# A change to a kernel

A Trainium2 kernel in Tile. Each change is traced through the code before it is run; then its result is given, and at the end why.

## The inputs

From the reference program:

~~~python
D_MODEL = 2048
BATCH = 1
SEQ = 256
DEPTH = 2
HEAD_DIM = 128
ATTN_WIDTH = D_MODEL // 2
N_Q_HEADS = ATTN_WIDTH // HEAD_DIM
N_KV_HEADS = N_Q_HEADS // 4
KV_WIDTH = N_KV_HEADS * HEAD_DIM
CONV_WIDTH = D_MODEL // 4
CONV_KERNEL = 31
SGU_WIDTH = D_MODEL // 4
SGU_HEAD_DIM = 128
SGU_HEADS = SGU_WIDTH // SGU_HEAD_DIM
CHUNK = 128
MIX_WIDTH = ATTN_WIDTH + CONV_WIDTH + SGU_WIDTH
IN_WIDTH = ATTN_WIDTH + 2 * KV_WIDTH + 2 * CONV_WIDTH + 2 * SGU_WIDTH
WINDOW = 128
BLOCK = 128
ROPE_THETA = 500000.0
ROT_DIM = HEAD_DIM // 4
D_FF = ((8 * D_MODEL // 3 + 255) // 256) * 256
EPS = 1e-6
kernel_name = "hybrid_parallel_groups_encoder"
_first_inputs = setup_inputs
_narrow_inputs = setup_inputs
~~~

The reference program's inputs, by name, type and shape:

~~~text
x: float32 [1, 256, 2048]
mix_norm_g: float32 [2, 2048]
w_in: float32 [2, 2048, 3584]
sink: float32 [2, 8]
conv_dw_w: float32 [2, 31, 512]
conv_dw_b: float32 [2, 512]
conv_ln_g: float32 [2, 512]
conv_ln_b: float32 [2, 512]
sgu_ln_g: float32 [2, 512]
sgu_ln_b: float32 [2, 512]
sgu_w: float32 [2, 4, 128, 128]
sgu_b: float32 [2, 4, 128]
w_out: float32 [2, 2048, 2048]
ffn_norm_g: float32 [2, 2048]
w_gate: float32 [2, 2048, 5632]
w_up: float32 [2, 2048, 5632]
w_down: float32 [2, 5632, 2048]
final_norm_g: float32 [2048]
~~~

## The kernel

This version passes the check below.

~~~python
import math
from contextlib import ExitStack
import numpy as np
import concourse.bass as bass
import concourse.tile as tile
from concourse import mybir
from concourse._compat import with_exitstack
F32 = mybir.dt.float32
F32R = mybir.dt.float32r
AF = mybir.ActivationFunctionType
ALU = mybir.AluOpType
AX = mybir.AxisListType
PSUM = bass.MemoryType.PSUM
P = 128
D = 2048
S = 256
DEPTH = 2
KT = D // P
NQ, NKV = 8, 2
FF = 5632
FT = FF // P
TAPS = 31
HALO = TAPS // 2
EPS = 1e-6
NEG = -3.0e38
SCALE = 1.0 / math.sqrt(128.0)
CH = 2048
HC = CH // 2
OFF_Q, OFF_K, OFF_V, OFF_CA, OFF_CG, OFF_U, OFF_VS = 0, 1024, 1280, 1536, 2048, 2560, 3072
MIX_FIRST = [0, 1, 2, 3, 4, 5, 6, 7, 12, 13, 14, 15]
MIX_CONV = [8, 9, 10, 11]
N_EARLY = 8
CONV_LATER = 1200
OUT_REST = [(late, m) for i in range(8) for late, m in ((0, 8 + i), (1, i))]
THIRDS = [(0, 16), (16, 16), (32, 12)]
C_G1, C_G2, C_GF = 0, 32, 64
C_L = 80
L_W, L_B, L_CG, L_CB, L_SINK, L_N = 0, 124, 128, 132, 136, 144
C_N = C_L + DEPTH * L_N
T_ID, T_MASK, T_COS, T_SIN, T_N = 0, 128, 640, 896, 1152
class Weights:
    AHEAD = 3
    def __init__(self, nc, w, raw_pool, split_pool):
        self.nc, self.w = nc, w
        self.n = w.shape[0]
        self.raw_pool, self.split_pool = raw_pool, split_pool
        self.raw, self.parts = {}, {}
        self.loaded = self.split_done = 0
        self.cur, self.off = -1, HC
    def load(self, pieces=1):
        i = self.loaded
        if i >= self.n:
            return
        t = self.raw_pool.tile([P, CH], F32, tag="raw", name=f"raw{i}")
        for k in range(pieces):
            c = slice(k * CH // pieces, (k + 1) * CH // pieces)
            self.nc.sync.dma_start(t[:, c], self.w[i, :, c])
        self.raw[i] = t
        self.loaded += 1
    def split(self, pieces=1):
        i = self.split_done
        if i >= 2 * self.n:
            return
        r = self.raw[i // 2][:, i % 2 * HC:(i % 2 + 1) * HC]
        h = self.split_pool.tile([P, HC], F32R, tag="wh", name=f"wh{i}")
        lo = self.split_pool.tile([P, HC], F32R, tag="wl", name=f"wl{i}")
        for k in range(pieces):
            c = slice(k * HC // pieces, (k + 1) * HC // pieces)
            self.nc.scalar.copy(out=h[:, c], in_=r[:, c])
            self.nc.vector.tensor_tensor(
                out=lo[:, c], in0=r[:, c], in1=h[:, c].bitcast(F32), op=ALU.subtract
            )
        self.parts[i] = (h, lo)
        self.split_done += 1
        if i % 2 == 1:
            self.raw.pop(i // 2)
            self.load()
    def take(self, n):
        if self.off == HC:
            self.parts.pop(self.cur, None)
            self.cur += 1
            self.off = 0
            while self.split_done <= min(self.cur + self.AHEAD, 2 * self.n - 1):
                self.split()
        h, lo = self.parts[self.cur]
        c = slice(self.off, self.off + n)
        self.off += n
        return h[:, c], lo[:, c]
@with_exitstack
def encoder_kernel(
    ctx: ExitStack,
    tc: tile.TileContext,
    xT: bass.AP,
    w: bass.AP,
    cst: bass.AP,
    lrow: bass.AP,
    tab: bass.AP,
    out: bass.AP,
):
    nc = tc.nc
    consts = ctx.enter_context(tc.tile_pool(name="consts", bufs=1))
    acts = ctx.enter_context(tc.tile_pool(name="acts", bufs=1))
    raw_pool = ctx.enter_context(tc.tile_pool(name="raw", bufs=3))
    split_pool = ctx.enter_context(tc.tile_pool(name="split", bufs=4))
    tmp = ctx.enter_context(tc.tile_pool(name="tmp", bufs=2))
    ps = ctx.enter_context(tc.tile_pool(name="ps", bufs=4, space=PSUM))
    pm = ctx.enter_context(tc.tile_pool(name="pm", bufs=3, space=PSUM))
    W = Weights(nc, w, raw_pool, split_pool)
    cs = consts.tile([P, C_N], F32, name="cs")
    tb = consts.tile([P, T_N], F32, name="tb")
    ones = consts.tile([P, P], F32, name="ones")
    eps = consts.tile([P, 1], F32, name="eps")
    mhalf = consts.tile([P, 2], F32, name="mhalf")
    zero = consts.tile([P, 1], F32, name="zero")
    nc.vector.memset(ones, 1.0)
    nc.vector.memset(eps, EPS)
    nc.vector.memset(mhalf, -0.5)
    nc.vector.memset(zero, 0.0)
    ident = tb[:, T_ID:T_ID + P]
    x = [acts.tile([P, S], F32, name=f"x{k}") for k in range(KT)]
    xs = [acts.tile([P, 2 * S], F32R, name=f"xs{k}") for k in range(KT)]
    hm = [acts.tile([P, 2, 2 * S], F32R, name=f"hm{k}") for k in range(KT // 2)]
    nc.sync.dma_start(cs, cst)
    nc.sync.dma_start(x[0], xT[:, 0, :])
    nc.sync.dma_start(x[1], xT[:, 1, :])
    W.load(pieces=4)
    for k in range(2, KT):
        nc.sync.dma_start(x[k], xT[:, k, :])
        if k in (5, 11):
            W.load()
    nc.sync.dma_start(tb, tab)
    def lcol(l, c, n=1):
        o = C_L + l * L_N + c
        return cs[:, o:o + n]
    def hm_part(i, part):
        return hm[i // 2][:, i % 2, part * S:(part + 1) * S]
    def hilo(dst_hi, dst_lo, src):
        nc.scalar.copy(out=dst_hi, in_=src)
        nc.vector.tensor_tensor(
            out=dst_lo, in0=src, in1=dst_hi.bitcast(F32), op=ALU.subtract
        )
    class Sums:
        def __init__(self, name):
            self.acc = tmp.tile([P, S], F32, tag="sqacc", name=f"sqacc_{name}")
            self.n = 0
        def add(self, k):
            if self.n == 0:
                nc.scalar.activation(self.acc, x[k], AF.Square)
            else:
                q = tmp.tile([P, S], F32, tag="sq", name="sq")
                nc.scalar.activation(q, x[k], AF.Square)
                nc.vector.tensor_tensor(out=self.acc, in0=self.acc, in1=q, op=ALU.add)
            self.n += 1
    def feed(k, gcol, sums):
        g = cs[:, gcol + k:gcol + k + 1]
        nc.scalar.activation(xs[k][:, :S], x[k], AF.Copy, scale=g)
        nc.vector.scalar_tensor_tensor(
            out=xs[k][:, S:], in0=x[k], scalar=g, in1=xs[k][:, :S].bitcast(F32),
            op0=ALU.mult, op1=ALU.subtract,
        )
        sums.add(k)
    def rstd_col(sq, n, name, own=""):
        pc = pm.tile([P, 512], F32, tag="pm" + own, name=f"pc_{name}", bufs=1 if own else 3)
        for t in range(2):
            nc.tensor.matmul(
                pc[:, t:t + 1], sq[:, t * P:(t + 1) * P], ones[:, 0:1], start=True, stop=True
            )
        c0 = tmp.tile([P, 2], F32, tag="c0" + own, name=f"c0_{name}")
        nc.vector.tensor_scalar(
            out=c0, in0=pc[:, 0:2], scalar1=1.0 / n, scalar2=EPS, op0=ALU.mult, op1=ALU.add
        )
        c1 = tmp.tile([P, 2], F32, tag="c1" + own, name=f"c1_{name}", bufs=3)
        nc.gpsimd.tensor_tensor(out=c1, in0=c0, in1=mhalf, op=ALU.pow)
        dg = tmp.tile([P, 2, P], F32, tag="dg" + own, name=f"dg_{name}", bufs=1)
        for t in range(2):
            nc.vector.tensor_scalar(
                out=dg[:, t, :], in0=ident, scalar1=c1[:, t:t + 1], scalar2=None, op0=ALU.mult
            )
        return c1, dg
    def rstd_bc(dg, name, own=""):
        pb = pm.tile([P, 512], F32, tag="pm" + own, name=f"pb_{name}", bufs=1 if own else 3)
        nc.tensor.matmul(
            pb[:, :S], ones, dg.rearrange("p a b -> p (a b)"), start=True, stop=True
        )
        r = tmp.tile([P, S], F32, tag="rbc" + own, name=f"rbc_{name}", bufs=1 if own else 2)
        nc.scalar.copy(out=r, in_=pb[:, :S])
        return r
    def norm(sums, name):
        col, dg = rstd_col(sums.acc, D, name)
        return col, rstd_bc(dg, name)
    def three(acc, wh, wl, xh, xl, first, last):
        nc.tensor.matmul(acc, wh, xh, start=first, stop=False)
        nc.tensor.matmul(acc, wh, xl, start=False, stop=False)
        nc.tensor.matmul(acc, wl, xh, start=False, stop=last)
    def xs_part(k, part):
        return xs[k][:, part * S:(part + 1) * S]
    def proj(kts, part, g):
        accs = [ps.tile([P, 512], F32, tag="ps", name=f"acc{i}") for i in range(g)]
        for i, k in enumerate(kts):
            wh, wl = W.take(g * P)
            for j in range(g):
                c = slice(j * P, (j + 1) * P)
                three(accs[j][:, :S], wh[:, c], wl[:, c], part(k, 0), part(k, 1),
                      i == 0, i == len(kts) - 1)
        return accs
    def proj_tok(width, g):
        accs = [ps.tile([P, 512], F32, tag="ps", name=f"acct{i}") for i in range(2)]
        for k in range(KT):
            wh, wl = W.take(width)
            for t in range(2):
                xh = xs[k][:, t * P:(t + 1) * P]
                xl = xs[k][:, S + t * P:S + (t + 1) * P]
                a = accs[t][:, :width]
                nc.tensor.matmul(a, xh, wh, start=(k == 0), stop=False)
                nc.tensor.matmul(a, xh, wl, start=False, stop=False)
                nc.tensor.matmul(a, xl, wh, start=False, stop=(k == KT - 1))
        return accs
    SWAP = [i + 16 if i < 16 else i - 16 for i in range(32)]
    def rope(t):
        sw = tmp.tile([32, 2, S], F32, tag="sw", name="sw", bufs=1)
        nc.vector.stream_shuffle(sw, t[:32], SWAP)
        cos = tb[:32, T_COS:T_COS + S].unsqueeze(1).to_broadcast([32, 2, S])
        sin = tb[:32, T_SIN:T_SIN + S].unsqueeze(1).to_broadcast([32, 2, S])
        nc.vector.tensor_tensor(out=sw, in0=sw, in1=sin, op=ALU.mult)
        nc.vector.tensor_tensor(out=t[:32], in0=t[:32], in1=cos, op=ALU.mult)
        nc.vector.tensor_tensor(out=t[:32], in0=t[:32], in1=sw, op=ALU.add)
    def scores(l, p, t, qT, kT, sc):
        g = p // 2
        pS = pm.tile([P, 2, S], F32, tag="pm", name="pS")
        for hh in range(2):
            nc.tensor.matmul(
                pS[:, hh, :], qT[:, hh, t * P:(t + 1) * P], kT[:, g, :], start=True, stop=True
            )
        sm = tmp.tile([P, 2, S + 1], F32, tag="sm", name="sm", bufs=4)
        mask = tb[:, T_MASK + t * S:T_MASK + (t + 1) * S].unsqueeze(1).to_broadcast([P, 2, S])
        nc.vector.scalar_tensor_tensor(
            out=sm[:, :, :S], in0=pS, scalar=sc[:, t:t + 1], in1=mask, op0=ALU.mult, op1=ALU.add
        )
        nc.vector.tensor_copy(sm[:, :, S], lcol(l, L_SINK + 2 * p, 2))
        nm = tmp.tile([P, 2], F32, tag="nm", name="nm", bufs=4)
        nc.vector.tensor_reduce(out=nm, in_=sm, axis=AX.X, op=ALU.max, negate=True)
        den = tmp.tile([P, 2], F32, tag="den", name="den", bufs=4)
        for hh in range(2):
            nc.scalar.activation(
                sm[:, hh, :], sm[:, hh, :], AF.Exp, bias=nm[:, hh:hh + 1],
                accum_out=den[:, hh:hh + 1],
            )
        rd = tmp.tile([P, 2], F32, tag="rd", name="rd", bufs=4)
        nc.vector.reciprocal(rd, den)
        for hh in range(2):
            nc.scalar.activation(
                sm[:, hh, :S], sm[:, hh, :S], AF.Copy, scale=rd[:, hh:hh + 1]
            )
        return sm
    def mix_values(p, t, sm, v):
        g = p // 2
        pT = pm.tile([P, 4, P], F32, tag="pm", name="pT")
        for hh in range(2):
            for kt in range(2):
                nc.tensor.transpose(
                    pT[:, 2 * hh + kt, :], sm[:, hh, kt * P:(kt + 1) * P], ident
                )
        pts = tmp.tile([P, 4, P], F32, tag="pts", name="pts")
        nc.scalar.copy(out=pts, in_=pT)
        po = pm.tile([P, 4, P], F32, tag="pm", name="po")
        for hh in range(2):
            for kt in range(2):
                nc.tensor.matmul(
                    po[:, hh, :], v[:, kt, g * P:(g + 1) * P], pts[:, 2 * hh + kt, :],
                    start=(kt == 0), stop=(kt == 1),
                )
        hilo(
            hm[p][:, :, t * P:(t + 1) * P], hm[p][:, :, S + t * P:S + (t + 1) * P], po[:, :2, :]
        )
    def glu(acc_a, acc_g, bc, cp):
        zg = tmp.tile([P, S], F32, tag="z", name="zg")
        nc.vector.tensor_tensor(out=zg, in0=acc_g[:, :S], in1=bc, op=ALU.mult)
        sg = tmp.tile([P, S], F32, tag="z2", name="sg")
        nc.scalar.activation(sg, zg, AF.Sigmoid)
        za = tmp.tile([P, S], F32, tag="z", name="za")
        nc.vector.tensor_tensor(out=za, in0=acc_a[:, :S], in1=bc, op=ALU.mult)
        nc.vector.tensor_tensor(out=cp[:, HALO:HALO + S], in0=za, in1=sg, op=ALU.mult)
    def conv_pair(l, pair, cpads, ys):
        for t in range(TAPS):
            for c in pair:
                cp, y, wt = cpads[c], ys[c], lcol(l, L_W + c * TAPS + t)
                if t == 0:
                    nc.vector.tensor_scalar(
                        out=y, in0=cp[:, 0:S], scalar1=wt, scalar2=lcol(l, L_B + c),
                        op0=ALU.mult, op1=ALU.add,
                    )
                else:
                    nc.vector.scalar_tensor_tensor(
                        out=y, in0=cp[:, t:t + S], scalar=wt, in1=y,
                        op0=ALU.mult, op1=ALU.add,
                    )
    def conv_norm(l, ys):
        s = tmp.tile([P, S], F32, tag="cs", name="csum", bufs=1)
        nc.vector.tensor_tensor(out=s, in0=ys[0], in1=ys[1], op=ALU.add)
        nc.vector.tensor_tensor(out=s, in0=s, in1=ys[2], op=ALU.add)
        nc.vector.tensor_tensor(out=s, in0=s, in1=ys[3], op=ALU.add)
        pmean = pm.tile([P, 512], F32, tag="pmc", name="pmean", bufs=1)
        nc.tensor.matmul(pmean[:, :S], ones, s, start=True, stop=True)
        mean = tmp.tile([P, S], F32, tag="cz", name="mean", bufs=1)
        nc.scalar.mul(mean, pmean[:, :S], 1.0 / 512)
        s2 = tmp.tile([P, S], F32, tag="cs", name="csq", bufs=1)
        for c in range(4):
            nc.vector.tensor_tensor(out=ys[c], in0=ys[c], in1=mean, op=ALU.subtract)
            if c == 0:
                nc.scalar.activation(s2, ys[c], AF.Square)
            else:
                q = tmp.tile([P, S], F32, tag="csq", name="cq", bufs=1)
                nc.scalar.activation(q, ys[c], AF.Square)
                nc.vector.tensor_tensor(out=s2, in0=s2, in1=q, op=ALU.add)
        _, dg = rstd_col(s2, 512, "cv", "c")
        r = rstd_bc(dg, "cv", "c")
        for c in range(4):
            nc.vector.tensor_tensor(out=ys[c], in0=ys[c], in1=r, op=ALU.mult)
            nc.scalar.activation(
                ys[c], ys[c], AF.Silu, bias=lcol(l, L_CB + c), scale=lcol(l, L_CG + c)
            )
            hilo(hm_part(8 + c, 0), hm_part(8 + c, 1), ys[c])
    def sgu_v(l, t, acc, rc, lr):
        vg = tmp.tile([P, 512], F32, tag="vg", name="vg")
        nc.scalar.activation(vg, acc, AF.Gelu, scale=rc[:, t:t + 1])
        st = tmp.tile([P, 6], F32, tag="bst", name="bst")
        nc.vector.bn_stats(out=st, in_=vg)
        mv = tmp.tile([P, 2], F32, tag="bmv", name="bmv")
        nc.vector.bn_aggr(out=mv, in_=st)
        ve = tmp.tile([P, 1], F32, tag="bve", name="bve")
        nc.vector.tensor_scalar(out=ve, in0=mv[:, 1:2], scalar1=EPS, scalar2=None, op0=ALU.add)
        rs = tmp.tile([P, 1], F32, tag="brs", name="brs")
        nc.gpsimd.tensor_tensor(out=rs, in0=ve, in1=mhalf[:, 0:1], op=ALU.pow)
        nc.vector.scalar_tensor_tensor(
            out=vg, in0=vg, scalar=mv[:, 0:1], in1=lr[:, 0:512], op0=ALU.subtract, op1=ALU.mult
        )
        nc.vector.scalar_tensor_tensor(
            out=vg, in0=vg, scalar=rs, in1=lr[:, 512:1024], op0=ALU.mult, op1=ALU.add
        )
        return vg
    def sgu_mix(vn, lr, spb):
        for h in range(4):
            psp = pm.tile([P, 4, P], F32, tag="pm", name="psp")
            for t in range(2):
                nc.tensor.matmul(
                    psp[:, t, :], vn[t][:, h * P:(h + 1) * P],
                    lr[:, 1536 + h * P:1536 + (h + 1) * P], start=True, stop=True,
                )
            bs = lr[:, 1024 + h * P:1024 + (h + 1) * P].unsqueeze(1).to_broadcast([P, 2, P])
            nc.vector.tensor_tensor(
                out=spb[h].rearrange("p (a b) -> p a b", a=2), in0=psp[:, :2, :], in1=bs,
                op=ALU.add,
            )
    def sgu_u(h, acc, bc, spb):
        z = tmp.tile([P, S], F32, tag="z", name="zu")
        nc.vector.tensor_tensor(out=z, in0=acc[:, :S], in1=bc, op=ALU.mult)
        ug = tmp.tile([P, S], F32, tag="z2", name="ug")
        nc.scalar.activation(ug, z, AF.Gelu)
        m = tmp.tile([P, S], F32, tag="z", name="mu")
        nc.vector.tensor_tensor(out=m, in0=ug, in1=spb[h], op=ALU.mult)
        hilo(hm_part(12 + h, 0), hm_part(12 + h, 1), m)
    W.split(pieces=2)
    sums = Sums("in")
    for k in range(KT):
        feed(k, C_G1, sums)
        if k % 4 == 1 and k < 10:
            W.split()
    for l in range(DEPTH):
        rc, bc = norm(sums, f"a{l}")
        lr = consts.tile([P, 2048], F32, tag="lr", name=f"lr{l}")
        nc.sync.dma_start(lr, lrow[l])
        cpads = [tmp.tile([P, S + 2 * HALO], F32, tag="cpad", name=f"cpad{c}", bufs=4)
                 for c in range(4)]
        ys = [tmp.tile([P, S], F32, tag="cy", name=f"cy{c}", bufs=4) for c in range(4)]
        for c in range(4):
            nc.gpsimd.memset(cpads[c][:, :HALO], 0.0)
            nc.gpsimd.memset(cpads[c][:, HALO + S:], 0.0)
        accs = proj(range(KT), xs_part, 4)
        for c in range(2):
            glu(accs[c], accs[2 + c], bc, cpads[c])
        with tc.high_priority(offset=-CONV_LATER):
            conv_pair(l, (0, 1), cpads, ys)
        sc = tmp.tile([P, 2], F32, tag="sc", name="sc")
        nc.vector.tensor_scalar(out=sc, in0=rc, scalar1=SCALE, scalar2=None, op0=ALU.mult)
        for c in range(2, 4):
            a = proj(range(KT), xs_part, 1)[0]
            g = proj(range(KT), xs_part, 1)[0]
            glu(a, g, bc, cpads[c])
        with tc.high_priority(offset=-CONV_LATER):
            conv_pair(l, (2, 3), cpads, ys)
            conv_norm(l, ys)
        kT = tmp.tile([P, 2, S], F32, tag="kT", name="kT", bufs=1)
        for g in range(2):
            a = proj(range(KT), xs_part, 1)[0]
            nc.vector.tensor_tensor(out=kT[:, g, :], in0=a[:, :S], in1=bc, op=ALU.mult)
        rope(kT)
        v = tmp.tile([P, 2, S], F32, tag="v", name="v", bufs=1)
        va = proj_tok(256, 1)
        for t in range(2):
            nc.scalar.activation(v[:, t, :], va[t][:, :S], AF.Copy, scale=rc[:, t:t + 1])
        before = []
        for p in range(4):
            qT = tmp.tile([P, 2, S], F32, tag="qT", name="qT", bufs=2)
            for hh in range(2):
                a = proj(range(KT), xs_part, 1)[0]
                nc.scalar.copy(out=qT[:, hh, :], in_=a[:, :S])
            rope(qT)
            now = [(p, t, scores(l, p, t, qT, kT, sc), v) for t in range(2)]
            for args in before:
                mix_values(*args)
            before = now
        for args in before:
            mix_values(*args)
        va = proj_tok(512, 1)
        vn = [sgu_v(l, t, va[t], rc, lr) for t in range(2)]
        spb = [tmp.tile([P, S], F32, tag="spb", name=f"spb{h}", bufs=4) for h in range(4)]
        sgu_mix(vn, lr, spb)
        for h in range(4):
            sgu_u(h, proj(range(KT), xs_part, 1)[0], bc, spb)
        sums = Sums(f"f{l}")
        def residual(m, a):
            nc.vector.tensor_tensor(out=x[m], in0=x[m], in1=a[:, :S], op=ALU.add)
        def finish(m, kts):
            residual(m, proj(kts, hm_part, 1)[0])
            feed(m, C_G2 + l * KT, sums)
        for m, a in enumerate(proj(MIX_FIRST, hm_part, 4)):
            residual(m, a)
        for m in range(4, N_EARLY):
            residual(m, proj(MIX_FIRST, hm_part, 1)[0])
        for kind, m in OUT_REST:
            finish(m, MIX_CONV if kind else MIX_FIRST + MIX_CONV)
        _, bc2 = norm(sums, f"b{l}")
        last_layer = l == DEPTH - 1
        sums = Sums(f"n{l}")
        for f0, fn in THIRDS:
            for j in range(fn):
                ag = proj(range(KT), xs_part, 1)[0]
                au = proj(range(KT), xs_part, 1)[0]
                z = tmp.tile([P, S], F32, tag="z", name="zf")
                nc.vector.tensor_tensor(out=z, in0=ag[:, :S], in1=bc2, op=ALU.mult)
                sg = tmp.tile([P, S], F32, tag="z2", name="sf")
                nc.scalar.activation(sg, z, AF.Silu)
                u = tmp.tile([P, S], F32, tag="z", name="uf")
                nc.vector.tensor_tensor(out=u, in0=au[:, :S], in1=bc2, op=ALU.mult)
                h = tmp.tile([P, S], F32, tag="z", name="hf")
                nc.vector.tensor_tensor(out=h, in0=u, in1=sg, op=ALU.mult)
                hilo(hm_part(j, 0), hm_part(j, 1), h)
            for m in range(KT):
                a = proj(range(fn), hm_part, 1)[0]
                nc.vector.tensor_tensor(out=x[m], in0=x[m], in1=a[:, :S], op=ALU.add)
                if f0 + fn == FT:
                    if last_layer:
                        sums.add(m)
                        nc.scalar.activation(
                            x[m], x[m], AF.Copy, scale=cs[:, C_GF + m:C_GF + m + 1]
                        )
                    else:
                        feed(m, C_G1 + (l + 1) * KT, sums)
    _, r = norm(sums, "fin")
    for k in range(KT):
        nc.vector.tensor_tensor(out=x[k], in0=x[k], in1=r, op=ALU.mult)
        nc.sync.dma_start(out[:, k, :], x[k])
def _pack_weights(w_in, w_out, w_gate, w_up, w_down):
    total = DEPTH * (w_in.shape[1] * w_in.shape[2] + D * D + 3 * D * FF)
    chunks = np.empty((total // (P * CH), P, CH), np.float32)
    pos = [0]
    def put(m, kts, col, g):
        n = len(kts) * g
        rows = m.reshape(-1, P, m.shape[1])
        seg = rows[list(kts), :, col:col + g].transpose(1, 0, 2).reshape(P, n)
        done = 0
        while done < n:
            c, o = divmod(pos[0], CH)
            k = min(n - done, CH - o)
            chunks[c, :, o:o + k] = seg[:, done:done + k]
            done += k
            pos[0] += k
    full = range(KT)
    for l in range(DEPTH):
        wi = w_in[l]
        first = np.concatenate(
            [wi[:, OFF_CA:OFF_CA + 256], wi[:, OFF_CG:OFF_CG + 256]], axis=1
        )
        put(first, full, 0, 512)
        for c in range(2, 4):
            put(wi, full, OFF_CA + c * P, P)
            put(wi, full, OFF_CG + c * P, P)
        for g in range(NKV):
            put(wi, full, OFF_K + g * P, P)
        put(wi, full, OFF_V, 256)
        for h in range(NQ):
            put(wi, full, OFF_Q + h * P, P)
        put(wi, full, OFF_VS, 512)
        for h in range(4):
            put(wi, full, OFF_U + h * P, P)
        put(w_out[l], MIX_FIRST, 0, 512)
        for m in range(4, N_EARLY):
            put(w_out[l], MIX_FIRST, m * P, P)
        for late, m in OUT_REST:
            put(w_out[l], MIX_CONV if late else MIX_FIRST + MIX_CONV, m * P, P)
        for f0, fn in THIRDS:
            for j in range(f0, f0 + fn):
                put(w_gate[l], full, j * P, P)
                put(w_up[l], full, j * P, P)
            for m in range(KT):
                put(w_down[l], range(f0, f0 + fn), m * P, P)
    assert pos[0] == chunks.shape[0] * CH
    return chunks
def _tables():
    tab = np.zeros((P, T_N), np.float32)
    tab[:, T_ID:T_ID + P] = np.eye(P, dtype=np.float32)
    q = np.arange(S)[:, None]
    k = np.arange(S)[None, :]
    mask = np.where(np.abs(q - k) <= 128, 0.0, NEG).astype(np.float32)
    tab[:, T_MASK:T_MASK + S] = mask[:P]
    tab[:, T_MASK + S:T_MASK + 2 * S] = mask[P:]
    pos = np.arange(S, dtype=np.float32)
    inv = np.float32(500000.0) ** (-np.arange(0, 32, 2, dtype=np.float32) / np.float32(32))
    ang = inv[:, None].astype(np.float32) * pos[None, :]
    tab[:16, T_COS:T_COS + S] = np.cos(ang)
    tab[16:32, T_COS:T_COS + S] = np.cos(ang)
    tab[:16, T_SIN:T_SIN + S] = -np.sin(ang)
    tab[16:32, T_SIN:T_SIN + S] = np.sin(ang)
    return tab
def _rows(a):
    return np.broadcast_to(a.reshape(1, -1), (P, a.size))
def kernel(**inputs):
    import concourse.bacc as _bacc
    from concourse.bass_utils import run_bass_kernel_spmd as _run
    a = {k: np.asarray(v) for k, v in inputs.items()}
    cst = np.empty((P, C_N), np.float32)
    lrow = np.empty((DEPTH, P, 2048), np.float32)
    cst[:, C_GF:C_GF + KT] = a["final_norm_g"].reshape(KT, P).T
    for l in range(DEPTH):
        cst[:, C_G1 + l * KT:C_G1 + (l + 1) * KT] = a["mix_norm_g"][l].reshape(KT, P).T
        cst[:, C_G2 + l * KT:C_G2 + (l + 1) * KT] = a["ffn_norm_g"][l].reshape(KT, P).T
        o = C_L + l * L_N
        cw = a["conv_dw_w"][l].reshape(TAPS, 4, P).transpose(2, 1, 0)
        cst[:, o + L_W:o + L_W + 4 * TAPS] = cw.reshape(P, 4 * TAPS)
        cst[:, o + L_B:o + L_B + 4] = a["conv_dw_b"][l].reshape(4, P).T
        cst[:, o + L_CG:o + L_CG + 4] = a["conv_ln_g"][l].reshape(4, P).T
        cst[:, o + L_CB:o + L_CB + 4] = a["conv_ln_b"][l].reshape(4, P).T
        cst[:, o + L_SINK:o + L_SINK + 8] = _rows(a["sink"][l])
        lrow[l, :, 0:512] = _rows(a["sgu_ln_g"][l])
        lrow[l, :, 512:1024] = _rows(a["sgu_ln_b"][l])
        lrow[l, :, 1024:1536] = _rows(a["sgu_b"][l])
        lrow[l, :, 1536:2048] = a["sgu_w"][l].transpose(2, 0, 1).reshape(P, 512)
    arrays = {
        "xT": np.ascontiguousarray(a["x"].reshape(S, KT, P).transpose(2, 1, 0)),
        "w": _pack_weights(a["w_in"], a["w_out"], a["w_gate"], a["w_up"], a["w_down"]),
        "cst": cst,
        "lrow": lrow,
        "tab": _tables(),
    }
    nc = _bacc.Bacc("TRN2", target_bir_lowering=False, num_devices=1)
    args = [
        nc.dram_tensor(k, v.shape, mybir.dt.from_np(v.dtype), kind="ExternalInput").ap()
        for k, v in arrays.items()
    ]
    args.append(nc.dram_tensor("out", (P, KT, S), F32, kind="ExternalOutput").ap())
    with tile.TileContext(nc, schedule_with_timeline_sim=True) as tc:
        encoder_kernel(tc, *args)
    r = _run(nc, [arrays], core_ids=[0])
    got = r.results[0]["out"]
    return np.ascontiguousarray(got.transpose(2, 1, 0).reshape(1, S, D))
~~~

## The check

Each version is built for the chip and then run in the instruction-level simulator with its race detector on. The run must end, and the outputs must be finite and agree with the reference within bounds. A version can fail by a data race, a semaphore race, a deadlock, NaN or inf, wrong values, a read of memory that it has not written, or a refusal by the build. The simulator fills memory that was never written with NaN and refuses most reads of bytes that still belong to an earlier tile. Tile gives a tile its slot at its first write; tiles of one tag take their slots in the order in which the code first writes them, while other ready work may be reordered; a deadlock over slots is found when the kernel is built.

## Change 1, to the kernel above

~~~diff
--- before.py
+++ after.py
@@ -117,18 +117,23 @@
     nc.vector.memset(mhalf, -0.5)
     nc.vector.memset(zero, 0.0)
     ident = tb[:, T_ID:T_ID + P]
+    warm = consts.tile([P, 1], F32, name="warm")
+    nc.scalar.activation(warm, zero, AF.Sigmoid)
     x = [acts.tile([P, S], F32, name=f"x{k}") for k in range(KT)]
     xs = [acts.tile([P, 2 * S], F32R, name=f"xs{k}") for k in range(KT)]
     hm = [acts.tile([P, 2, 2 * S], F32R, name=f"hm{k}") for k in range(KT // 2)]
-    nc.sync.dma_start(cs, cst)
+    nc.sync.dma_start(cs[:, :KT], cst[:, :KT])
     nc.sync.dma_start(x[0], xT[:, 0, :])
-    nc.sync.dma_start(x[1], xT[:, 1, :])
     W.load(pieces=4)
-    for k in range(2, KT):
+    for k in range(1, 4):
         nc.sync.dma_start(x[k], xT[:, k, :])
-        if k in (5, 11):
-            W.load()
-    nc.sync.dma_start(tb, tab)
+    W.load(pieces=2)
+    for k in range(4, 8):
+        nc.sync.dma_start(x[k], xT[:, k, :])
+    W.load(pieces=2)
+    nc.sync.dma_start(tb[:, :P], tab[:, :P])
+    for k in range(8, KT):
+        nc.sync.dma_start(x[k], xT[:, k, :])
     def lcol(l, c, n=1):
         o = C_L + l * L_N + c
         return cs[:, o:o + n]
@@ -194,6 +199,28 @@
         nc.tensor.matmul(acc, wl, xh, start=False, stop=last)
     def xs_part(k, part):
         return xs[k][:, part * S:(part + 1) * S]
+    def wide(kts, both):
+        acc = ps.tile([P, 2 * S], F32, tag="ps", name="accw")
+        for i, k in enumerate(kts):
+            wh, wl = W.take(P)
+            xhl = both(k)
+            nc.tensor.matmul(acc, wh, xhl, start=(i == 0), stop=False)
+            nc.tensor.matmul(acc[:, :S], wl, xhl[:, :S], start=False, stop=(i == len(kts) - 1))
+        return acc
+    def scaled(acc, bc):
+        low = tmp.tile([P, S], F32, tag="z2", name="low")
+        nc.scalar.copy(out=low, in_=acc[:, S:])
+        z = tmp.tile([P, S], F32, tag="z", bufs=3, name="zw")
+        nc.vector.tensor_tensor(out=z, in0=acc[:, :S], in1=low, op=ALU.add)
+        nc.vector.tensor_tensor(out=z, in0=z, in1=bc, op=ALU.mult)
+        return z
+    def hm_both(i):
+        return hm[i // 2][:, i % 2, :]
+    def residual(m, acc, halves):
+        for i in range(halves):
+            nc.vector.tensor_tensor(
+                out=x[m], in0=x[m], in1=acc[:, i * S:(i + 1) * S], op=ALU.add
+            )
     def proj(kts, part, g):
         accs = [ps.tile([P, 512], F32, tag="ps", name=f"acc{i}") for i in range(g)]
         for i, k in enumerate(kts):
@@ -273,11 +300,11 @@
             hm[p][:, :, t * P:(t + 1) * P], hm[p][:, :, S + t * P:S + (t + 1) * P], po[:, :2, :]
         )
     def glu(acc_a, acc_g, bc, cp):
-        zg = tmp.tile([P, S], F32, tag="z", name="zg")
+        zg = tmp.tile([P, S], F32, tag="z", bufs=3, name="zg")
         nc.vector.tensor_tensor(out=zg, in0=acc_g[:, :S], in1=bc, op=ALU.mult)
         sg = tmp.tile([P, S], F32, tag="z2", name="sg")
         nc.scalar.activation(sg, zg, AF.Sigmoid)
-        za = tmp.tile([P, S], F32, tag="z", name="za")
+        za = tmp.tile([P, S], F32, tag="z", bufs=3, name="za")
         nc.vector.tensor_tensor(out=za, in0=acc_a[:, :S], in1=bc, op=ALU.mult)
         nc.vector.tensor_tensor(out=cp[:, HALO:HALO + S], in0=za, in1=sg, op=ALU.mult)
     def conv_pair(l, pair, cpads, ys):
@@ -352,23 +379,20 @@
                 op=ALU.add,
             )
     def sgu_u(h, acc, bc, spb):
-        z = tmp.tile([P, S], F32, tag="z", name="zu")
+        z = tmp.tile([P, S], F32, tag="z", bufs=3, name="zu")
         nc.vector.tensor_tensor(out=z, in0=acc[:, :S], in1=bc, op=ALU.mult)
         ug = tmp.tile([P, S], F32, tag="z2", name="ug")
         nc.scalar.activation(ug, z, AF.Gelu)
-        m = tmp.tile([P, S], F32, tag="z", name="mu")
+        m = tmp.tile([P, S], F32, tag="z", bufs=3, name="mu")
         nc.vector.tensor_tensor(out=m, in0=ug, in1=spb[h], op=ALU.mult)
         hilo(hm_part(12 + h, 0), hm_part(12 + h, 1), m)
-    W.split(pieces=2)
     sums = Sums("in")
     for k in range(KT):
         feed(k, C_G1, sums)
-        if k % 4 == 1 and k < 10:
-            W.split()
+        if k % 2 == 0 and k < 8:
+            W.split(pieces=2 if k < 4 else 1)
     for l in range(DEPTH):
         rc, bc = norm(sums, f"a{l}")
-        lr = consts.tile([P, 2048], F32, tag="lr", name=f"lr{l}")
-        nc.sync.dma_start(lr, lrow[l])
         cpads = [tmp.tile([P, S + 2 * HALO], F32, tag="cpad", name=f"cpad{c}", bufs=4)
                  for c in range(4)]
         ys = [tmp.tile([P, S], F32, tag="cy", name=f"cy{c}", bufs=4) for c in range(4)]
@@ -382,6 +406,8 @@
             conv_pair(l, (0, 1), cpads, ys)
         sc = tmp.tile([P, 2], F32, tag="sc", name="sc")
         nc.vector.tensor_scalar(out=sc, in0=rc, scalar1=SCALE, scalar2=None, op0=ALU.mult)
+        if l == 0:
+            nc.sync.dma_start(cs[:, KT:], cst[:, KT:])
         for c in range(2, 4):
             a = proj(range(KT), xs_part, 1)[0]
             g = proj(range(KT), xs_part, 1)[0]
@@ -389,6 +415,10 @@
         with tc.high_priority(offset=-CONV_LATER):
             conv_pair(l, (2, 3), cpads, ys)
             conv_norm(l, ys)
+        if l == 0:
+            nc.sync.dma_start(tb[:, P:], tab[:, P:])
+        lr = consts.tile([P, 2048], F32, tag="lr", name=f"lr{l}")
+        nc.sync.dma_start(lr, lrow[l])
         kT = tmp.tile([P, 2, S], F32, tag="kT", name="kT", bufs=1)
         for g in range(2):
             a = proj(range(KT), xs_part, 1)[0]
@@ -418,15 +448,13 @@
         for h in range(4):
             sgu_u(h, proj(range(KT), xs_part, 1)[0], bc, spb)
         sums = Sums(f"f{l}")
-        def residual(m, a):
-            nc.vector.tensor_tensor(out=x[m], in0=x[m], in1=a[:, :S], op=ALU.add)
         def finish(m, kts):
-            residual(m, proj(kts, hm_part, 1)[0])
+            residual(m, wide(kts, hm_both), 2)
             feed(m, C_G2 + l * KT, sums)
         for m, a in enumerate(proj(MIX_FIRST, hm_part, 4)):
-            residual(m, a)
+            residual(m, a, 1)
         for m in range(4, N_EARLY):
-            residual(m, proj(MIX_FIRST, hm_part, 1)[0])
+            residual(m, wide(MIX_FIRST, hm_both), 2)
         for kind, m in OUT_REST:
             finish(m, MIX_CONV if kind else MIX_FIRST + MIX_CONV)
         _, bc2 = norm(sums, f"b{l}")
@@ -434,20 +462,16 @@
         sums = Sums(f"n{l}")
         for f0, fn in THIRDS:
             for j in range(fn):
-                ag = proj(range(KT), xs_part, 1)[0]
-                au = proj(range(KT), xs_part, 1)[0]
-                z = tmp.tile([P, S], F32, tag="z", name="zf")
-                nc.vector.tensor_tensor(out=z, in0=ag[:, :S], in1=bc2, op=ALU.mult)
-                sg = tmp.tile([P, S], F32, tag="z2", name="sf")
-                nc.scalar.activation(sg, z, AF.Silu)
-                u = tmp.tile([P, S], F32, tag="z", name="uf")
-                nc.vector.tensor_tensor(out=u, in0=au[:, :S], in1=bc2, op=ALU.mult)
-                h = tmp.tile([P, S], F32, tag="z", name="hf")
-                nc.vector.tensor_tensor(out=h, in0=u, in1=sg, op=ALU.mult)
+                ag = wide(range(KT), lambda k: xs[k])
+                au = wide(range(KT), lambda k: xs[k])
+                z = scaled(ag, bc2)
+                u = scaled(au, bc2)
+                nc.scalar.activation(z, z, AF.Silu)
+                h = tmp.tile([P, S], F32, tag="z2", name="hf")
+                nc.vector.tensor_tensor(out=h, in0=u, in1=z, op=ALU.mult)
                 hilo(hm_part(j, 0), hm_part(j, 1), h)
             for m in range(KT):
-                a = proj(range(fn), hm_part, 1)[0]
-                nc.vector.tensor_tensor(out=x[m], in0=x[m], in1=a[:, :S], op=ALU.add)
+                residual(m, wide(range(fn), hm_both), 2)
                 if f0 + fn == FT:
                     if last_layer:
                         sums.add(m)
@@ -456,9 +480,11 @@
                         )
                     else:
                         feed(m, C_G1 + (l + 1) * KT, sums)
-    _, r = norm(sums, "fin")
+    _, dg = rstd_col(sums.acc, D, "fin")
+    pb = pm.tile([P, 512], F32, tag="pm", name="pb_fin")
+    nc.tensor.matmul(pb[:, :S], ones, dg.rearrange("p a b -> p (a b)"), start=True, stop=True)
     for k in range(KT):
-        nc.vector.tensor_tensor(out=x[k], in0=x[k], in1=r, op=ALU.mult)
+        nc.vector.tensor_tensor(out=x[k], in0=x[k], in1=pb[:, :S], op=ALU.mult)
         nc.sync.dma_start(out[:, k, :], x[k])
 def _pack_weights(w_in, w_out, w_gate, w_up, w_down):
     total = DEPTH * (w_in.shape[1] * w_in.shape[2] + D * D + 3 * D * FF)
~~~

### Trace

1. The diff, hunk by hunk.
 - Start: new `warm` [P,1], a Sigmoid of `zero`; `cs` loads only columns 0..15, `tb` only columns 0..127; the `x` and `raw` loads are interleaved anew.
 - New helpers: `wide` (one "ps" bank, 512 columns), `scaled` (tags "z", "z2"), `hm_both`, and `residual` over one or two halves.
 - `glu` and `sgu_u`: tag "z" goes to bufs=3.
 - First feed loop: splits at k = 0, 2, 4, 6; the `lr` load leaves the loop head.
 - Layer loop: `cs[:, KT:]` is loaded after `sc`; `tb[:, P:]` and `lr` after `conv_norm`.
 - Output projection and FFN use `wide`; the final scale reads PSUM `pb` directly.

2. `warm`: `nc.vector.memset(zero, 0.0)` is traced before the Sigmoid, so its input is written. Nothing reads `warm`. ScalarE writes SBUF legally. Closed.

3. Loads and splits. Three `W.load` calls fill the three "raw" slots. The split at k=0 makes part 0 from raw0. The split at k=2 makes part 1, pops raw0 and loads raw3 into that slot once raw0's readers finish. The splits at k=4 and 6 make parts 2 and 3 and load raw4. The first `take` has cur=0 and `split_done` 4, and the loop runs while 4 <= 3, so it adds none. At cur=1, part 4 takes the slot of part 0, whose readers were all traced earlier. The split order has no cycle.

4. First feed: does `feed(k, C_G1, sums)` read written gains? `g = cs[:, gcol + k:gcol + k + 1]` with gcol 0 and k 0..15 covers columns 0..15, exactly `cs[:, :KT]`. Closed. `ident` is columns 0..127 of `tb`, loaded before `norm`. Closed.

5. Remaining `cs` columns, layer 0. With `C_L = 80`, `lcol(0, L_W + c * TAPS + t)` is column 80 + 31c + t: for c=0, t=0 column 80; for c=1, t=15 column 126; for c=1, t=30 column 141. The bias `lcol(l, L_B + c)` is column 204 or 205. All lie beyond 15.
 Who writes them before the first read? The traced order in layer 0 is: `glu` for c = 0, 1; `conv_pair(l, (0, 1), cpads, ys)`; the `sc` instruction; then `if l == 0: nc.sync.dma_start(cs[:, KT:], cst[:, KT:])`. No other line writes columns 16 and up.

6. Could `tc.high_priority(offset=-CONV_LATER)` put the convolution behind the load? It changes priority, while dependencies come from the access history as instructions are traced. At the trace of `scalar1=wt`, columns 80 and 204 have no writer, so no read-after-write edge exists. The DMA traced later overlaps those bytes and has the convolution as earlier reader, so it gets a write-after-read edge: it waits for all 62 instructions of the pair. Thus on every schedule the first pair reads columns 80..141 and 204..205 while never written. `cs` has its slot from the first partial DMA, and that DMA covered only 64 bytes per partition. The suspicion is confirmed. The consequence is unwritten bytes read as the weights for `ys[0]` and `ys[1]`.

7. The other users of late columns: `conv_pair(l, (2, 3), ...)` (columns 142..203, and 206 and 207) and `conv_norm` (208..215) are traced after the load, and `L_SINK` (216 on), C_G2, layer 1's part of C_G1 and C_GF later still. Layer 1's `lcol` columns start at 224 and are loaded by then. Only the first pair of layer 0 is ahead of its data.

8. `tb[:, P:]`: the mask starts at 128 and cos at 640. First readers are `rope(kT)` and `scores`, both traced after the load. `lr` is read first by `sgu_v`, also later; in layer 1 the single slot is retaken after the last `sgu_mix` reader. Both close.

9. `wide`: first trip i=0, `matmul(acc, wh, xhl, start=True)` clears the bank's bits and writes 512 fp32 columns, one bank; then `wl` adds to columns 0..255. Middle trips accumulate on both halves; no second `start` appears in that bank, so the high half keeps its sums. On the last trip `stop` is given only on the first half; the Trainium skill says the last flag has no observable effect. `wh*xh + wl*xh` lands low and `wh*xl` high, and the sum matches `three`. Weight order is unchanged: P columns per k, as packed. `hm_both(i)` is [P, 512], hi then lo. Closed.

10. `scaled`: `low` is copied from PSUM, and the add then has one PSUM input, which is the allowed count. "z" slots: z, u live together, 3 slots; "z2": low, low, hf in code order, each low read before the hf needs a slot. In-place Silu is elementwise. The final scale reads `pb[:, :S]` with `x[k]` in SBUF: one PSUM input too. `residual` is likewise legal.

11. Space, in bytes per partition. Constants 14784, acts 81920, raw 24576, split 32768: 154048. The large tmp tags, with "z" at 3072: 56832, plus about 128 of padding for `sm` and `cpad`. Small tiles at 32 each: 4 in consts, 10 for c0/c1, 12 for nm/den/rd, 8 for bn, 2 for sc, 36 in all, 1152. The total is 212160 against about 212800. It fits with about 650 left. PSUM stays at 4 "ps" + 3 "pm" + "pmc" = 8 banks.

12. Weighing. One fault stands and it is certain on every schedule: the convolution of channel groups 0 and 1 in layer 0 reads `cs` columns that the only writer fills afterwards. The simulator's fill makes those bytes NaN, but the read of unwritten memory comes first. The forecast is a failure by an uninitialised read.

Verdict before the run: it reads memory that it has not written, or goes out of bounds (chance of passing: 3 in 100).

### Result

The version read memory that it had not written, or went out of bounds.

~~~text
RuntimeError: Attempt to read data for sbuf tensor cs_76 (id: 6) accessed memory that's uninitialized
~~~

## Trying a fix

Steps 5 and 6 found this fault. The message's `cs_76` is the tile `cs`, whose columns from 16 up are unwritten when the first `conv_pair` of layer 0 reads column 80; 76 and id 6 only label the tensor. The load must be traced before that call.

~~~diff
--- before.py
+++ after.py
@@ -403,10 +403,10 @@
         for c in range(2):
             glu(accs[c], accs[2 + c], bc, cpads[c])
+        if l == 0:
+            nc.sync.dma_start(cs[:, KT:], cst[:, KT:])
         with tc.high_priority(offset=-CONV_LATER):
             conv_pair(l, (0, 1), cpads, ys)
         sc = tmp.tile([P, 2], F32, tag="sc", name="sc")
         nc.vector.tensor_scalar(out=sc, in0=rc, scalar1=SCALE, scalar2=None, op0=ALU.mult)
-        if l == 0:
-            nc.sync.dma_start(cs[:, KT:], cst[:, KT:])
         for c in range(2, 4):
             a = proj(range(KT), xs_part, 1)[0]
~~~

With the load traced before both convolution pairs, each reader of columns 16 and up gets a read-after-write edge. The load needs no slot and waits for no reader, so it adds no cycle, and space is unchanged. The later loads of `tb[:, P:]` and `lr` already precede their readers. What remains is a fault hidden so far, such as the treatment of `wide`, which gives `stop` on one half of its bank only. A pass is likely. Chance of passing: 88 in 100.

The patched version passed the check.

The pass confirms in the simulator that tracing the load of `cs[:, KT:]` before the first `conv_pair` cures the fault; the patched version was not run on a chip. The `stop` on one half in `wide` brought no failure there. The split load stays and the order added is the needed one. Given up is only the load's place behind the first pair and `sc`. It could also stand before `proj(range(KT), xs_part, 4)`.

## Why change 1 failed

A read with no earlier writer in traced order gets no dependency on a later one, which waits for the read instead. The rule comes from how Tile tracks accesses as the code is traced. Before the change, the whole load `nc.sync.dma_start(cs, cst)` stood ahead of every reader.

A chip would be harmed: by the code the taps would be whatever those SBUF bytes held (not run).

The trace in hindsight. Steps 5 and 6 decided it and hold: step 5 set the pair's columns against their sole, later writer, and step 6 showed that the priority offset leaves the load waiting behind the pair. The patched version keeps the `wide`, `scaled`, `warm`, `tb` and `lr` changes, so for the build and simulator its pass bears out together the points closed in steps 2, 3 and 8 to 11, though no run tested one of them alone. No second fault showed.

To carry over. When a constant load is split and its tail moved later, compute the columns of every reader between the old place and the new one, including work under a lowered priority, because trace order decides whether the read depends on the load.
